# A change to a kernel

A Trainium2 kernel in raw Bass. Each change is traced through the code before it is run; then its result is given, and at the end why.

## The inputs

From the reference program:

~~~python
D_MODEL = 2048
BATCH = 1
SEQ = 256
DEPTH = 2
DEC_BATCH = 8
DEC_SEQ = 8
PAST_LEN = 2048
PAGE_SIZE = 128
N_A_LAYERS = DEPTH // 2
N_B_LAYERS = DEPTH - N_A_LAYERS
HEAD_SIZE_A = 64
N_HEADS_A = D_MODEL // HEAD_SIZE_A
D_DECAY_LORA = max(32, int(round(1.8 * math.sqrt(D_MODEL) / 32)) * 32)
D_AAA_LORA = max(32, int(round(1.8 * math.sqrt(D_MODEL) / 32)) * 32)
HEAD_DIM_B = 128
N_HEADS_B = D_MODEL // HEAD_DIM_B
Q_BLOCK = 128
RMS_EPS = 1e-6
LNX_EPS = 64e-5
kernel_name = "rwkv7_yoco_stickbreaking_step"
_drawn_inputs = setup_inputs
def setup_inputs(seed: int = 0) -> dict:
    key = jax.random.key(seed)
    ks = jax.random.split(key, 32)
    f32 = jnp.float32
    D = D_MODEL
    nrm = lambda i, shape: jax.random.normal(ks[i], shape, f32)
    n_pages = PAST_LEN // PAGE_SIZE
    n_used = DEC_BATCH * n_pages
    n_pool = n_used + max(1, n_used // 4)
    page_table = jax.random.permutation(ks[6], n_pool)[:n_used].reshape(DEC_BATCH, n_pages).astype(jnp.int32)
    return {
        "x_prompt": nrm(0, (BATCH, SEQ, D)),
        "x_sample": nrm(1, (DEC_BATCH, DEC_SEQ, D)),
        "state_shift": nrm(2, (N_A_LAYERS, DEC_BATCH, D)),
        "state_wkv": 0.1 * nrm(3, (N_A_LAYERS, DEC_BATCH, N_HEADS_A, HEAD_SIZE_A, HEAD_SIZE_A)),
        "cache_k": nrm(4, (n_pool, PAGE_SIZE, N_HEADS_B, HEAD_DIM_B)),
        "cache_v": nrm(5, (n_pool, PAGE_SIZE, N_HEADS_B, HEAD_DIM_B)),
        "page_table": page_table,
        "a_norm": 1.0 + 0.02 * nrm(7, (N_A_LAYERS, D)),
        "a_mu": jax.random.uniform(ks[8], (N_A_LAYERS, 6, D), f32),
        "a_w_rkvg": nrm(9, (N_A_LAYERS, 4, D, D)) * D ** -0.5,
        "a_w0": jax.random.uniform(ks[10], (N_A_LAYERS, D), f32, minval=-3.0, maxval=1.0),
        "a_w1": nrm(11, (N_A_LAYERS, D, D_DECAY_LORA)) * D ** -0.5,
        "a_w2": nrm(12, (N_A_LAYERS, D_DECAY_LORA, D)) * 0.1 * D_DECAY_LORA ** -0.5,
        "a_a0": 0.1 * nrm(13, (N_A_LAYERS, D)),
        "a_a1": nrm(14, (N_A_LAYERS, D, D_AAA_LORA)) * D ** -0.5,
        "a_a2": nrm(15, (N_A_LAYERS, D_AAA_LORA, D)) * 0.1 * D_AAA_LORA ** -0.5,
        "a_k_k": 0.85 + 0.05 * nrm(16, (N_A_LAYERS, D)),
        "a_k_a": 1.0 + 0.05 * nrm(17, (N_A_LAYERS, D)),
        "a_r_k": 0.1 * nrm(18, (N_A_LAYERS, N_HEADS_A, HEAD_SIZE_A)),
        "a_lnx_g": 1.0 + 0.02 * nrm(19, (N_A_LAYERS, D)),
        "a_lnx_b": 0.02 * nrm(20, (N_A_LAYERS, D)),
        "a_w_o": nrm(21, (N_A_LAYERS, D, D)) * D ** -0.5,
        "kv_norm": 1.0 + 0.02 * nrm(22, (D,)),
        "w_kv": nrm(23, (D, 2 * D)) * D ** -0.5,
        "b_norm": 1.0 + 0.02 * nrm(24, (N_B_LAYERS, D)),
        "b_w_qg": nrm(25, (N_B_LAYERS, D, 2 * D)) * D ** -0.5,
        "b_logit_bias": jax.random.uniform(ks[28], (N_B_LAYERS, N_HEADS_B), f32, minval=-10.0, maxval=-4.0),
        "b_w_o": nrm(26, (N_B_LAYERS, D, D)) * D ** -0.5,
        "final_norm": 1.0 + 0.02 * nrm(27, (D,)),
    }
def setup_inputs(seed=0):
    import zlib
    import numpy as np
    out = dict(_drawn_inputs(seed))
    spreads = {}
    factors = {'a_w1': 5.793,
     'a_w2': 5.987,
     'a_k_k': 3.556,
     'a_lnx_g': 6.903,
     'a_lnx_b': 6.741,
     'kv_norm': 2.827,
     'b_norm': 8.0,
     'final_norm': 2.828}
    for name, (base, spread) in spreads.items():
        noise = np.random.default_rng([zlib.crc32(name.encode()), seed]).standard_normal(out[name].shape)
        drawn = base * np.exp(spread * noise) if base else spread * noise
        out[name] = __import__('jax').numpy.asarray(drawn.astype(out[name].dtype))
    for name, factor in factors.items():
        out[name] = (out[name] * factor).astype(out[name].dtype)
    return out
~~~

## The kernel

This version passes the check below. Parts that the changes do not touch are left out, as marked.

~~~python
import math
from contextlib import ExitStack
import concourse.bass as bass
from concourse import mybir
F32 = mybir.dt.float32
F32R = mybir.dt.float32r
I32 = mybir.dt.int32
ALU = mybir.AluOpType
ACT = mybir.ActivationFunctionType
P = 128
D = 2048
NM = D // P
SEQ, NB, TS = 256, 8, 8
TOK = SEQ + NB * TS
LORA = 96
NHB, DH = 16, 128
PAGE, NPAGE = 128, 16
L = 64
NCH = SEQ // L
RMS_EPS, LNX_EPS = 1e-6, 64e-5
DECAY = math.exp(-0.5)
SCALE = 1.0 / math.sqrt(DH)
# ... lines 23 to 29 stand in the diff
SPILL = [n for n in PROJ if n not in RESIDUAL] + ["s", "a"]
SP_I = {n: i for i, n in enumerate(SPILL)}
QC = 4
GW = 512
LEAD = 4
class Core:
    pass
def weight_buffers(nc, ctx, c_):
    def sb(name, shape):
        return ctx.enter_context(nc.sbuf_tensor(c_.name(name), shape, F32))
    c_.wraw = sb("wraw", [P, 4, QC, GW])
    c_.stage = sb("stage", [P, 4, TOK])
    c_.sig = sb("sig", [P, 4, TOK])
    c_.xtmp = sb("xtmp", [P, 2, 4, TOK])
    c_.xsq = c_.xtmp[:, 0]
    c_.rs = sb("rs", [P, TOK])
def x_buffers(nc, ctx, c_):
    c_.xhi = ctx.enter_context(nc.sbuf_tensor(c_.name("xhi"), [P, NM, TOK], F32R))
    c_.xlo = ctx.enter_context(nc.sbuf_tensor(c_.name("xlo"), [P, NM, TOK], F32R))
# ... lines 49 to 51 left out
def load_group(c_, sp, n, grp, prior):
    for q in range(4):
        if prior is not None:
            sp.wait_ge(c_.wlo_ready, 4 * prior + q + 1)
        sp.dma_start(c_.wraw[:, q], weight_chunk(c_, n, grp, q)).then_inc(c_.w_in[q], 16)
def store_group(c_, sp, n, grp, g_all, spilled):
    sp.wait_ge(c_.evacuated, 4 * g_all + 4 + LEAD)
    dst = c_.spill[SP_I[PROJ[n]]].rearrange("m p t -> p m t")[:, bass.ds(4 * grp, 4), :]
    sp.dma_start(dst, c_.stage[:]).then_inc(c_.stored, 16)
# ... lines 61 to 74 left out
def pe_projection(c_, pe, n, x_base):
    with pe.Fori(0, 4) as grp:
        g_all = grp + 4 * n
        for q in range(4):
            s = q % 2
            pe.wait_ge(c_.wlo_ready, 4 * g_all + q + 1)
# ... lines 81 to 96 left out
def wait_chunk_used(c_, eng, g_all, q):
    if q < 3:
        eng.wait_ge(c_.chunk_used, 3 * g_all + q + 1)
    else:
        eng.wait_ge(c_.bank_full, 4 * g_all + 4)
# ... lines 102 to 117 left out
    if n is None or PROJ[n] not in GATED:
# ... lines 119 to 123 left out
def dve_evacuate(c_, dve, n, g_all, grp):
# ... lines 125 to 127 left out
    for m in range(4):
# ... lines 129 to 137 left out
        if name in GATED:
            before = 16 * sum(PROJ[i] in GATED for i in range(n))
# ... lines 140 to 158 left out
def act_projection(c_, act, n, prev, roll=None, rolled=None, first=None):
# ... lines 160 to 174 left out
    group(g0, prev, g0 - 1, before_1=last_quarter if rolled is not None else None,
          first=first)
# ... lines 177 to 182 left out
def dve_projection(c_, dve, n, prev, roll=None, rolled=None, source=None, source_now=None, first=None):
# ... lines 184 to 209 left out
def opening(nc, c_, a):
    with ExitStack() as ctx:
        def sb(name, shape, dt=F32):
            return ctx.enter_context(nc.sbuf_tensor(name, shape, dt))
        def sem(name):
            return ctx.enter_context(nc.semaphore(name))
# ... lines 216 to 234 left out
        def quarter(x, q):
            return x[:, 4 * q:4 * q + 4]
# ... lines 237 to 370 left out
    c_.whi = ctx.enter_context(nc.sbuf_tensor(c_.name("whi"), [P, 2, QC, GW], F32R))
    c_.wlo = ctx.enter_context(nc.sbuf_tensor(c_.name("wlo"), [P, 2, QC, GW], F32R))
    c_.psP = ctx.enter_context(nc.psum_tensor(c_.name("psP"), [P, 4, 512], F32))
# ... lines 374 to 407 left out
        self.sem, self.names, self.n, self.seen = sem, {x: i for i, x in enumerate(names)}, len(names), 0
# ... lines 409 to 417 left out
CH = NCH + 1
# ... lines 419 to 434 left out
    while any(place is not None for place, _ in ahead):
# ... lines 436 to 450 left out
class Banks:
# ... lines 452 to 456 left out
    def before(self, name):
        first, out = self.turns.index(name), []
# ... lines 459 to 467 left out
def mask_buffers(nc, ctx, c_):
    def sb(name, shape):
        return ctx.enter_context(nc.sbuf_tensor("rw_" + name, shape, F32))
    c_.masks = ctx.enter_context(nc.semaphore("rw_masks"))
    c_.blk, c_.blkm, c_.I2 = sb("blk", [P, P]), sb("blkm", [P, P]), sb("I2", [P, HS])
    c_.m8 = sb("m8", [P, L])
    c_.mFI, c_.mSI, c_.m3 = sb("mFI", [P, 2, L]), sb("mSI", [P, 2, L]), sb("m3", [P, 3, L])
    c_.keep, c_.mJ = sb("keep", [P, TOK]), sb("mJ", [P, NB // 2])
# ... lines 476 to 525 left out
    c_.n_masks = n[0]
def recurrence(nc, c_, a):
    with ExitStack() as ctx:
        def sem(name):
            return ctx.enter_context(nc.semaphore("rw_" + name))
        def sb(name, shape):
            return ctx.enter_context(nc.sbuf_tensor("rw_" + name, shape, F32))
        F, Q, R = (Stage(nc, ctx, x) for x in "FPR")
# ... lines 534 to 537 left out
        cs, pm, pi, kk, sq, rn, k2, rk, ka = (sb(x, [P, TOK]) for x in
# ... lines 539 to 542 left out
        D, Dt, D2, D2t, D4t, W = (sb(x, [P, CH, L]) for x in ("D", "Dt", "D2", "D2t", "D4t", "W"))
# ... lines 544 to 897 left out
        def _(pe):
# ... lines 899 to 1026 left out
            def run(t):
# ... lines 1028 to 1036 left out
                for name in steps_of("R", "t"):
# ... lines 1038 to 1088 left out
                    else:
# ... lines 1090 to 1109 left out
                        else:
# ... lines 1111 to 1113 left out
                            R.v.wait(pe, f"SA{c}", t)
                            R.t.done(both(ps, [(Vn[j][:, c], rk_[c])]
# ... lines 1116 to 1122 stand in the diff
ZW = P + SEQ
KB = 2
NBLK = NPAGE // KB
# ... lines 1126 to 1132 stand in the diff
AT_LATE = AT_COLS - AT_BIAS
def first_chunk(n):
# ... lines 1135 to 1148 stand in the diff
    if i < 32:
        return CHUNK * i + GAP
    if i < first_chunk(BO):
        return WINDOW + SHARED * (i - 32)
    return ENDING + CHUNK * (i - first_chunk(BO))
def chunk_span(i):
    return SHARED if 32 <= i < first_chunk(BO) else CHUNK
# ... lines 1156 to 1166 stand in the diff
    return SAMPLE + BLOCK * (k + part)
def head_time(h, part=0.0):
    return HEADS + HEAD * (h + part)
def new_time(b, part=0.0):
    return NEWS + NEWLY * (b + part)
# ... lines 1172 to 1175 left out
def trunk(nc, c_, a):
    with ExitStack() as ctx:
        def sb(name, shape, dt=F32):
            return ctx.enter_context(nc.sbuf_tensor("at_" + name, shape, dt))
        def sem(name):
            return ctx.enter_context(nc.semaphore("at_" + name))
        kraw, vraw = sb("kraw", [P, KRING, KB, NHB, PAGE]), sb("vraw", [P, VRING, D])
        stage, xtmp, rs = sb("stage", [P, 4, TOK]), sb("xtmp", [P, 4, TOK]), sb("rs", [P, TOK])
        qS, gS, oN, oS = (sb(x, [P, NHB, NEW]) for x in ("qS", "gS", "oN", "oS"))
# ... lines 1185 to 1187 left out
        pt = sb("pt", [1, NB * NPAGE], I32)
        biasQ = c_.consts[:, 3:4]
        pick = c_.ident[:].rearrange("p (g i q) -> p i g q", g=4, i=4)
        with ExitStack() as ring:
            wraw = ring.enter_context(nc.sbuf_tensor(c_.name("wraw"), [P, 4, QC, GW], F32))
# ... lines 1193 to 1207 stand in the diff
        vn = [sb(f"p_vn{j}", [P, 2, P]) for j in range(3)]
        yp = [sb(f"p_y{j}", [P, SEQ]) for j in range(2)]
# ... lines 1210 to 1213 left out
        pn_z, pn_turn, pn_fin, pn_er = psE[:, 0:NEW], psE[0:NEW, 64:192], psE[:, 192:320], psE[:, 320:448]
        k_in, v_in = [sem(f"k_in{j}") for j in range(2)], [sem(f"v_in{j}") for j in range(2)]
# ... lines 1216 to 1221 stand in the diff
        rc_ready, arg_ready, att_ready = (sem(x) for x in ("rc", "arg", "att"))
        att_turned, st_ready = sem("att_turned"), sem("st")
        o_copied, final_summed, final_out = sem("o_copied"), sem("final_summed"), sem("final_out")
        c_scaled, c_added, c_hi, c_low = (sem(x) for x in ("c_scaled", "c_added", "c_hi", "c_low"))
        n_q, n_vturned, n_vnew = sem("n_q"), sem("n_vturned"), sem("n_vnew")
# ... lines 1227 to 1247 stand in the diff
            return x.rearrange("p (i g q) -> p i g q", i=4, g=4)
        def of_sequence(x, b):
# ... lines 1250 to 1256 left out
        def quarter(x, q):
            return x[:, 4 * q:4 * q + 4]
        block = ctx.enter_context(nc.Block())
        @block.sync
        def _(sp):
            def sample_part(x):
                return c_.spill[SP_I[x]].rearrange("m p t -> p m t")[:, :, SEQ:TOK]
            def page(k, pg):
                return sp.value_load(pt[0:1, bass.ds(NPAGE * (k // NBLK) + KB * (NBLK - 1 - k % NBLK) + pg, 1)])
            def load_chunk(i):
                n, grp, q, g_all = parts(i)
                if i >= 4:
# ... lines 1269 to 1275 stand in the diff
                    sp.wait_ge(scored, k - KRING + 1)
                src = a["cache_k"][bass.ds(page(k, pg), 1), :, :, :].rearrange("o d h s -> (o d) h s")
                sp.dma_start(kraw[:, k % KRING, pg], src).then_inc(k_in[k % 2], 16)
            def load_value(k, pg):
                i = KB * k + pg
                if i >= VRING:
                    sp.wait_ge(valued, i - VRING + 1)
                src = a["cache_v"][bass.ds(page(k, pg), 1), :, :, :].rearrange("o s h d -> (o s) (h d)")
                sp.dma_start(vraw[:, i % VRING], src).then_inc(v_in[k % 2], 16)
# ... lines 1285 to 1302 left out
            def stores():
                for i in range(first_chunk(QP) + 3, first_chunk(BO), 4):
                    n, grp, q, g_all = parts(i)
                    yield evacuation_time(i, 3) + 3.0
                    sp.wait_ge(c_.evacuated, 4 * g_all + 4 + LEAD)
# ... lines 1308 to 1346 stand in the diff
            sp.dma_start(pt[:], a["page_table"].rearrange("(o b) n -> o (b n)", o=1)).then_inc(pt_in, 16)
# ... lines 1348 to 1356 stand in the diff
        def _(pool):
            pool.memset(qp[:], 0.0).then_inc(made, 1)
            def squares(n, j):
                for m in range(12):
                    yield evacuation_time(first_chunk(n) + 4 * (m // 4) + 3, m % 4) + 2.0
                    pool.wait_ge(c_.evacuated, 4 * 4 * n + m + 1 + LEAD)
                    r = c_.resT[:, m]
# ... lines 1364 to 1370 left out
            def queries():
                pool.wait_ge(made, 1)
                for b in range(NB):
                    yield SAMPLE - 4.0 if b == 0 else block_time(NBLK * (b - 1), 1.0)
                    if b == 0:
                        pool.wait_ge(qs_ready, NHB)
                    if b >= 2:
# ... lines 1378 to 1385 stand in the diff
                    yield new_time(b, -0.6)
                    if b >= 2:
                        Nt.wait(pool, "scored", b - 2)
                    pool.tensor_copy(padded(qn[:, b % 2]), by_group(b)).then_inc(n_q, 1)
            def heads():
# ... lines 1391 to 1407 stand in the diff
            act.preload_act_table_set("natural_log_exp_and_others")
            def splits():
                for i in range(NT):
                    yield split_time(i)
                    n, grp, q, g_all = parts(i)
                    act.wait_ge(c_.w_in[q], 16 * g_all + 16)
                    if i >= 2:
                        wait_chunk_used(c_, act, GW0 + (i - 2) // 4, (i - 2) % 4)
                    if i == first_chunk(BO):
# ... lines 1417 to 1423 stand in the diff
                        k = 4 * grp + m
                        act.wait_ge(c_.bank_full, 4 * g_all + m + 1)
                        if m == 0:
                            act.wait_ge(c_.stored, spilled_before(G2) + 16 * grp)
# ... lines 1428 to 1432 left out
            def norm(n, j):
                last = first_chunk(n) + 15
                for m in range(12, NM):
                    yield evacuation_time(last, m % 4) + 0.6
                    act.wait_ge(c_.evacuated, 4 * 4 * n + m + 1 + LEAD)
                    if m >= 14:
                        act.wait_ge(acc_ready, 4 * j + m - 13)
                    act.activation(sq[1 + m % 2], c_.resT[:, m], ACT.Square).then_inc(act_sq, 1)
                yield evacuation_time(last, 3) + 2.5
                act.wait_ge(summed, j + 1)
                act.activation(rs[:], psM[:, 0:TOK], ACT.Ln, bias=c_.consts[:, 0:1], scale=1.0 / D).then_inc(c_.ln_ready, 1)
# ... lines 1444 to 1457 stand in the diff
                    yield block_time(k, 0.42)
# ... lines 1459 to 1471 left out
            def turned():
                for k in range(NK):
# ... lines 1474 to 1477 left out
                    act.activation(st[:, k % 2].rearrange("p t r -> p (t r)"), psT[:, 0:BK], ACT.Copy).then_inc(st_ready, 1)
                    if k % NBLK == NBLK - 1:
# ... lines 1480 to 1484 left out
                        act.activation(osb[:], psO[:], ACT.Copy).then_inc(o_copied, 1)
            def combined():
                for b in range(NB):
                    yield combine_time(b) + 1.0
                    act.wait_ge(c_added, b + 1)
                    act.activation(of_sequence(c_.xhi, SEQ // TS + b), of_sequence(oS, b), ACT.Copy).then_inc(c_hi, 1)
            def news():
                yield NEWS - 3.0
                act.wait_ge(n_vturned, 1)
                act.activation(vnew[:, 0:D // 4], psP[0:NEW, 2], ACT.Copy).then_inc(n_vnew, 1)
                act.activation(vnew[:, D // 4:D // 2], psP[0:NEW, 3], ACT.Copy).then_inc(n_vnew, 1)
                act.wait_ge(n_vturned, 2)
                act.activation(vnew[:, D // 2:3 * D // 4], psP[0:NEW, 2], ACT.Copy).then_inc(n_vnew, 1)
                act.activation(vnew[:, 3 * D // 4:D], psP[0:NEW, 3], ACT.Copy).then_inc(n_vnew, 1)
                for b in range(NB):
                    yield new_time(b, 0.15)
                    Nv.wait(act, "z", b)
                    if b:
                        Na.wait(act, "er", b - 1)
# ... lines 1504 to 1524 left out
            def heads():
                for h in range(NHB):
                    yield head_time(h, 0.4)
                    act.wait_ge(p_vturned, h + 1)
                    if h >= 3:
                        act.wait_ge(p_valued, h - 2)
                    act.activation(vn[h % 3][:].rearrange("p t d -> p (t d)"), psB[:, 0:SEQ], ACT.Copy).then_inc(p_vn, 1)
# ... lines 1532 to 1540 left out
            def heads_weights():
                for h in range(NHB):
# ... lines 1543 to 1549 left out
                    act.activation(attT[:], psA[:, 0:ZW], ACT.Copy).then_inc(p_attT, 1)
            def heads_out():
                for h in range(NHB):
                    yield head_time(h, 2.5)
                    act.wait_ge(p_y, h + 1)
                    act.activation(c_.xhi[:, h, 0:SEQ], yp[h % 2][:], ACT.Copy).then_inc(p_hi, 1)
            def ending():
                for m in range(NM):
# ... lines 1558 to 1563 left out
                    v = VEC["final_norm"] * NM + m
                    act.activation(c_.resT[:, m], c_.resT[:, m], ACT.Copy, scale=c_.vec[:, v:v + 1]).then_inc(y_scaled, 1)
            side_by_side(splits(), gates(), norm(WO, 0), operands(), sample(), turned(), combined(), news(), heads(),
                         heads_weights(), heads_out(), norm(BO, 1), ending())
        @block.vector
# ... lines 1569 to 1575 stand in the diff
            def evacuations():
                for i in range(3, NT, 4):
                    n, grp, q, g_all = parts(i)
                    name = PROJ[n]
                    for m in range(4):
                        yield evacuation_time(i, m) + (1.6 if name == "g2" else 0.0)
                        dve.wait_ge(c_.bank_full, 4 * g_all + m + 1)
                        ps, k = psP[:, m, 0:TOK], 4 * grp + m
                        if name in RESIDUAL:
                            dve.tensor_tensor(c_.resT[:, k], ps, c_.resT[:, k], ALU.add).then_inc(c_.evacuated, 1)
                            continue
                        if name == "q":
                            dve.tensor_scalar(qS[:, k], psP[:, m, SEQ:TOK], SCALE, None, ALU.mult).then_inc(qs_ready, 1)
                        if name == "g2":
                            dve.wait_ge(sig_ready, k + 1)
                            dve.tensor_tensor(stage[:, m], ps, stage[:, m], ALU.mult).then_inc(c_.evacuated, 1)
                            continue
                        if m == 0:
                            dve.wait_ge(c_.stored, spilled_before(n) + 16 * grp)
                        dve.tensor_copy(stage[:, m], ps).then_inc(c_.evacuated, 1)
            def norm(n, j):
                last = first_chunk(n) + 15
                for m in range(12, NM):
                    yield evacuation_time(last, m % 4) + 1.1
                    if m == 12:
                        dve.wait_ge(pool_acc, 12 * (j + 1))
                    else:
# ... lines 1603 to 1626 stand in the diff
                    yield block_time(k, 0.36)
                    dve.wait_ge(scored, k + 1)
# ... lines 1629 to 1642 left out
                    dve.tensor_tensor(z_, z_, w_, ALU.subtract).then_inc(arg_ready, 1)
# ... lines 1644 to 1648 left out
            def combined():
                for b in range(NB):
# ... lines 1651 to 1654 left out
                    dve.tensor_tensor(o, o, of_sequence(gS, b), ALU.mult).then_inc(c_scaled, 1)
# ... lines 1656 to 1659 left out
                    dve.tensor_tensor(of_sequence(c_.xlo, SEQ // TS + b), o, of_sequence(c_.xhi, SEQ // TS + b),
                                      ALU.subtract).then_inc(c_low, 1)
            def news():
                for b in range(NB):
# ... lines 1664 to 1683 left out
                    if b == 0:
                        dve.wait_ge(gs_in, 16)
# ... lines 1686 to 1689 left out
            def heads():
                for h in range(NHB):
                    z_ = zp[h % 3]
                    yield head_time(h, 0.2)
                    dve.wait_ge(p_scored, h + 1)
# ... lines 1695 to 1709 left out
                    dve.tensor_tensor(z_[:], z_[:], rp[:], ALU.subtract).then_inc(p_arg, 1)
            def heads_out():
                for h in range(NHB):
                    yield head_time(h, 2.1)
                    dve.wait_ge(p_valued, h + 1)
                    dve.wait_ge(p_g_in[h % GRING], 16 * (h // GRING + 1))
                    if h >= 2:
                        dve.wait_ge(p_low, h - 1)
                    dve.tensor_tensor(yp[h % 2][:], psB[:, 0:SEQ], G[h % GRING][:], ALU.mult).then_inc(p_y, 1)
                    yield head_time(h, 2.7)
                    dve.wait_ge(p_hi, h + 1)
# ... lines 1721 to 1733 stand in the diff
        def _(pe):
            def projections():
                for i in range(NT):
                    n, grp, q, g_all = parts(i)
                    for m in range(4):
# ... lines 1739 to 1748 stand in the diff
                        if q == 0:
                            pe.wait_ge(c_.evacuated, 4 * g_all + m - 3 + LEAD)
                        for k in range(QC):
# ... lines 1752 to 1757 stand in the diff
                        if q == 3:
                            last.then_inc(c_.bank_full, 1)
                    if q < 3:
                        last.then_inc(c_.chunk_used, 1)
            def norm(n, j):
                yield evacuation_time(first_chunk(n) + 15, 3) + 2.0
                pe.wait_ge(acc_ready, 4 * (j + 1))
                if j:
                    pe.wait_ge(final_out, NB)
# ... lines 1767 to 1782 left out
            def turns():
                for k in range(NK):
# ... lines 1785 to 1804 left out
                    if k % NBLK == NBLK - 1:
                        yield block_time(k, 2.2)
                        pe.wait_ge(o_copied, b + 1)
                        if b == 0:
                            pe.wait_ge(c_.rs_ready, 2)
# ... lines 1810 to 1813 left out
                                             osb[:, i * P:(i + 1) * P], pick[:, i], start=True, stop=True)
                        last.then_inc(final_summed, 1)
# ... lines 1816 to 1822 stand in the diff
                    last = pe.transpose(psP[0:NEW, 2 + h // 4 % 2, P * (h % 4):P * (h % 4) + P], vS[:, h], c_.ident[:])
                    if h % 8 == 7:
                        last.then_inc(n_vturned, 1)
                for b in range(NB):
                    yield new_time(b)
# ... lines 1828 to 1843 left out
                    if b:
                        Na.wait(pe, "osn", b - 1)
# ... lines 1846 to 1849 left out
                    Na.wait(pe, "er", b)
                    Nt.done(pe.matmul(pn_er, er[:], c_.ident[:], start=True, stop=True), "spread")
                    yield new_time(b, 0.78)
                    Na.wait(pe, "osn", b)
                    for i in range(4):
                        last = pe.matmul(pn_fin[:, 32 * i:32 * i + 32].rearrange("p (g q) -> p g q", g=4),
                                         osn[:, i * P:(i + 1) * P], pick[:, i], start=True, stop=True)
                    Nt.done(last, "picked")
            def heads():
                for h in range(NHB):
                    j = h % 2
                    yield head_time(h)
# ... lines 1862 to 1868 stand in the diff
                        pe.wait_ge(p_attT, h - 1)
                    pe.matmul(psA[:, 0:P], Q[j][:, 0:P], K[j][:, 0:P], start=True, stop=True)
                    pe.matmul(psA[:, P:ZW], Q[j][:, P:SEQ], K[j][:, 0:SEQ], start=True, stop=True).then_inc(p_scored, 1)
                    yield head_time(h, 0.25)
                    pe.wait_ge(p_v_in[j], times(h))
# ... lines 1874 to 1879 left out
                    last.then_inc(p_vturned, 1)
            def heads_values():
                for h in range(NHB):
                    yield head_time(h, 1.6)
                    pe.wait_ge(p_att, h + 1)
                    pe.wait_ge(p_z, min(h + 2, NHB))
# ... lines 1886 to 1891 left out
                    pe.wait_ge(p_vn, min(h + 2, NHB))
                    pe.matmul(psB[:, 0:P], v[:, 0], attT[:, 0:P], start=True, stop=True)
                    pe.matmul(psB[:, P:SEQ], v[:, 0], attT[:, P:2 * P], start=True, stop=False)
                    pe.matmul(psB[:, P:SEQ], v[:, 1], attT[:, 2 * P:ZW], start=False, stop=True).then_inc(p_valued, 1)
            side_by_side(projections(), norm(WO, 0), sample(), turns(), news(), heads(), heads_values(), norm(BO, 1))
def program(nc, a):
    c_ = Core()
    with ExitStack() as ctx:
        def sb(name, shape, dt=F32):
            return ctx.enter_context(nc.sbuf_tensor(name, shape, dt))
        def sem(name):
            return ctx.enter_context(nc.semaphore(name))
# ... lines 1904 to 1909 left out
        c_.name = name
        c_.W = a["weights"]
        c_.spill = [a["o_" + x] if x in ("kk", "kv") else
                    nc.dram_tensor("spill_" + x, [NM, P, TOK], F32, kind="Internal").ap() for x in SPILL]
        c_.ident = sb("ident", [P, P])
        c_.ones = sb("ones", [P, P])
        c_.consts = sb("consts", [P, 4])
        c_.vec = sb("vec", [P, NM * len(VECS)])
        c_.resT = sb("resT", [P, NM, TOK])
        x_buffers(nc, ctx, c_)
        c_.wlo_ready = sem("wlo_ready")
        c_.whi_ready = sem("whi_ready")
        c_.evacuated = sem("evacuated")
        c_.stored = sem("stored")
        c_.bank_full = sem("bank_full")
        c_.chunk_used = sem("chunk_used")
        c_.sig_ready = sem("sig_ready")
        c_.xtmp_ready = sem("xtmp_ready")
        c_.xhi_ready = sem("xhi_ready")
        c_.x_ready = sem("x_ready")
        c_.ln_ready = sem("ln_ready")
        c_.rs_ready = sem("rs_ready")
        c_.w_in = [sem(f"w_in{q}") for q in range(4)]
# ... lines 1933 to 2008 left out
~~~

## The check

Each version is built for the chip and then run in the instruction-level simulator with its race detector on. The run must end, and the outputs must be finite and agree with the reference within bounds. A version can fail by a data race, a semaphore race, a deadlock, NaN or inf, wrong values, a read of memory that it has not written, or a refusal by the build. The simulator fills memory that was never written with NaN and refuses most reads of bytes that still belong to an earlier tile.

## Change 1, to the kernel above

~~~diff
--- before.py
+++ after.py
@@ -23,7 +23,7 @@
 VECS = ["a_norm", "kv_norm", "b_norm", "final_norm", "mu0", "mu1", "mu2", "mu3", "mu4", "mu5",
         "w0", "a0", "k_k", "k_a", "r_k", "lnx_g", "lnx_b"]
 VEC = {n: i for i, n in enumerate(VECS)}
-PROJ = ["r", "k", "v", "g", "wo", "q", "g2", "kk", "kv", "bo"]
+PROJ = ["r", "k", "v", "g", "wo", "q", "kk", "kv", "g2", "bo"]
 PB = {n: i for i, n in enumerate(PROJ)}
 GATED = ("g", "g2")
 RESIDUAL = ("wo", "bo")
@@ -1116,7 +1116,7 @@
                                           + ([(ST[c - 1][:], ar[:, c, 1])] if c else [])
                                           + [(SA[c][:], rb[c])]), name)
             stages(front, products, run)
-WO, QP, G2, KP, VP, BO = (PB[x] for x in ("wo", "q", "g2", "kk", "kv", "bo"))
+WO, QP, KP, VP, G2, BO = (PB[x] for x in ("wo", "q", "kk", "kv", "g2", "bo"))
 GW0 = 4 * WO
 NT = 16 * (BO - WO + 1)
 MASKED = -1e30
@@ -1126,7 +1126,7 @@
 BK = KB * PAGE
 NEW = NB * TS
 NK = NB * NBLK
-KRING, VRING, GRING = 2, 3, 4
+KRING, VRING, HRING, GRING = 2, 3, 4, 6
 AT_BIASQ, AT_BIAS, AT_MASK = 0, 2, 2 + NHB
 AT_NEW = AT_MASK + ZW
 AT_COLS = AT_NEW + 2 * NEW - TS
@@ -1135,14 +1135,14 @@
     return 16 * (n - WO)
 def parts(i):
     return WO + i // 16, i % 16 // 4, i % 4, GW0 + i // 4
-CHUNK, SHARED = 7.0, 12.7
+CHUNK, SHARED = 7.0, 13.4
 GAP = 10.0
-BLOCK = 12.2
+BLOCK = 12.0
 WINDOW = 32 * CHUNK + GAP
 SAMPLE = WINDOW + 8.0
-HEADS, HEAD = WINDOW + 48 * SHARED + 22.0, 7.6
-NEWS, NEWLY = HEADS + 4.0, 15.0
-ENDING = SAMPLE + BLOCK * (NK + 2.6)
+HEADS, HEAD = WINDOW + 48 * SHARED + 4.0, 7.8
+NEWS, NEWLY = HEADS + 4.0, 12.0
+ENDING = SAMPLE + BLOCK * (NK + 1.8)
 def chunk_time(i):
     if i < 16:
         return CHUNK * i
@@ -1156,11 +1156,19 @@
 def split_time(i):
     first = first_chunk(BO)
     if first <= i < first + 2:
-        return ENDING - 30.0 + 5.0 * (i - first)
+        return head_time(NHB - 1, 2.9) + 2.2 * (i - first)
     return chunk_time(i - 1) + 0.2
+def low_time(i):
+    if i == 16:
+        return evacuation_time(15, 3) + 1.8
+    return split_time(i) + 2.4
 def load_time(i):
     first = first_chunk(BO)
-    return max(split_time(i - 4) + 5.0, ENDING - 50.0 if i >= first else 0.0) + 0.01 * (i % 4)
+    if first <= i < first + 2:
+        return new_time(NB, 0.4) + 0.1 * (i - first)
+    if first + 2 <= i < first + 4:
+        return head_time(NHB - 1, 0.5) + 0.1 * (i - first)
+    return low_time(i - 4) + 2.6 + 0.01 * (i % 4)
 def evacuation_time(i, m):
     return chunk_time(i) + chunk_span(i) * (m + 1) / 4 + 0.3
 def block_time(k, part=0.0):
@@ -1193,15 +1201,15 @@
             whi = ring.enter_context(nc.sbuf_tensor(c_.name("whi"), [P, 2, QC, GW], F32R))
             wlo = ring.enter_context(nc.sbuf_tensor(c_.name("wlo"), [P, 2, QC, GW], F32R))
         kN, vS = sb("kN", [P, NHB, NEW]), sb("vS", [P, NHB, NEW])
-        vnew, qn = sb("vnew", [NEW, D]), sb("qn", [P, 2, 4, 160])
-        z_n, w_n, st_n = sb("z_new", [P, NEW]), sb("w_new", [P, NEW]), sb("st_new", [NEW, P])
-        er, osn = sb("er", [P, P]), sb("o_new", [P, 512])
+        vnew = sb("vnew", [NEW, D])
+        Q, K, V = ([sb(f"p_{x}{j}", [P, SEQ]) for j in range(HRING)] for x in "qkv")
         late = sb("late", [P, AT_LATE])
-        n_cols = 2 * NHB * NEW + D + 2 * 4 * 160 + 2 * NEW + P + P + 512 + AT_LATE
-        sb("pad", [P, 4 * QC * GW - n_cols])
+        z_n, w_n = sb("z_new", [P, NEW]), sb("w_new", [P, NEW])
+        sb("pad", [P, 2 * QC * GW - 3 * HRING * SEQ - AT_LATE - 2 * NEW])
         bias, mask, new_mask = (late[:, x - AT_BIAS:y - AT_BIAS] for x, y in
                                 ((AT_BIAS, AT_MASK), (AT_MASK, AT_NEW), (AT_NEW, AT_COLS)))
-        Q, K, V = ([sb(f"p_{x}{j}", [P, SEQ]) for j in range(2)] for x in "qkv")
+        qn, st_n = sb("qn", [P, 2, 4, 160]), sb("st_new", [NEW, P])
+        er, osn = sb("er", [P, P]), sb("o_new", [P, 512])
         zp = [sb(f"p_z{j}", [P, ZW]) for j in range(3)]
         G = [sb(f"p_g{j}", [P, SEQ]) for j in range(GRING)]
         zadd, wp, rp, attT = (sb("p_" + x, [P, ZW]) for x in ("zadd", "w", "rc", "attT"))
@@ -1216,6 +1224,7 @@
         pt_in, fixed_in, late_in, made = sem("pt_in"), sem("fixed_in"), sem("late_in"), sem("made")
         kn_in, vs_in, gs_in = sem("kn_in"), sem("vs_in"), sem("gs_in")
         pool_sq, pool_acc, act_sq, acc_ready, summed = (sem(x) for x in ("pool_sq", "pool_acc", "act_sq", "acc", "summed"))
+        first_hi, first_x = sem("first_hi"), sem("first_x")
         qs_ready, sig_exp, sig_ln, sig_ready = (sem(x) for x in ("qs_ready", "sig_exp", "sig_ln", "sig_ready"))
         q_ready, scored, valued, z_ready = (sem(x) for x in ("q_ready", "scored", "valued", "z_ready"))
         abs_ready, exp_ready, ln_ready, sp_ready = (sem(x) for x in ("abs", "exp", "ln", "sp"))
@@ -1227,21 +1236,21 @@
         Nt, Na, Nv = (Marks(sem("new_" + x), names.split()) for x, names in
                        (("t", "scored turned valued spread picked"), ("a", "abs exp ln att er st osn"),
                         ("v", "z sp rc arg o gate")))
-        p_q_in, p_k_in, p_v_in = ([sem(f"p_{x}_in{j}") for j in range(2)] for x in "qkv")
+        p_q_in, p_k_in, p_v_in = ([sem(f"p_{x}_in{j}") for j in range(HRING)] for x in "qkv")
         p_g_in = [sem(f"p_g_in{j}") for j in range(GRING)]
         p_scored, p_vturned, p_turned, p_valued = (sem(x) for x in ("p_scored", "p_vturned", "p_turned", "p_valued"))
         p_zadd, p_z, p_sp, p_rc, p_arg, p_y = (sem(x) for x in ("p_zadd", "p_z", "p_sp", "p_rc", "p_arg", "p_y"))
         p_abs, p_exp, p_ln, p_vn, p_att, p_attT = (sem(x) for x in ("p_abs", "p_exp", "p_ln", "p_vn", "p_att", "p_attT"))
         p_hi, p_low = sem("p_hi"), sem("p_low")
-        y_scaled, y_ready, y_stored = sem("y_scaled"), [sem(f"y_ready{q}") for q in range(4)], sem("y_stored")
+        y_scaled, y_normed, y_ready, y_stored = (sem(x) for x in ("y_scaled", "y_normed", "y_ready", "y_stored"))
         acc, sq = xtmp[:, 0], [xtmp[:, 1 + j] for j in range(3)]
         all_split = 4 * (GW0 + 20)
-        kv_done = 4 * (GW0 + 20)
-        kv_out = 4 * (GW0 + 20) + LEAD
+        heads_from = 4 * (GW0 + 20)
+        banks_free = 4 * (GW0 + 20) + LEAD
         def spilled_before(n):
             return 16 * (16 + 4 * (n - QP)) + 1
         def times(h):
-            return 16 * (h // 2 + 1)
+            return 16 * (h // HRING + 1)
         def by_lane(x, b):
             return x[:, :, TS * b:TS * b + TS].rearrange("p (g i) q -> p i g q", i=4)
         def lanes(x):
@@ -1269,7 +1278,9 @@
                     sp.wait_ge(c_.wlo_ready, 4 * GW0 + i - 3)
                 if i == first_chunk(BO):
                     Nv.wait(sp, "gate", NB - 1)
+                elif i == first_chunk(BO) + 2:
                     sp.wait_ge(p_z, NHB)
+                    sp.wait_ge(p_vturned, NHB)
                 sp.dma_start(wraw[:, q], weight_chunk(c_, n, grp, q)).then_inc(c_.w_in[q], 16)
             def load_key(k, pg):
                 if k >= KRING:
@@ -1308,39 +1319,34 @@
                     dst = c_.spill[SP_I[PROJ[n]]].rearrange("m p t -> p m t")[:, 4 * grp:4 * grp + 4, :]
                     sp.dma_start(dst, stage[:]).then_inc(c_.stored, 16)
             def news():
-                yield chunk_time(first_chunk(KP)) + 20.0
-                sp.wait_ge(c_.stored, spilled_before(KP))
-                sp.dma_start(gS[:], sample_part("g2")).then_inc(gs_in, 16)
-                yield split_time(first_chunk(BO) - 1) + 6.0
+                yield low_time(first_chunk(BO) - 1) + 2.6
                 sp.wait_ge(c_.wlo_ready, all_split)
-                sp.wait_ge(c_.stored, spilled_before(VP))
+                sp.wait_ge(c_.stored, spilled_before(G2))
                 sp.dma_start(late[:], a["at_fixed"][:, AT_BIAS:AT_COLS]).then_inc(late_in, 16)
                 sp.dma_start(kN[:], sample_part("kk")).then_inc(kn_in, 16)
-                yield HEADS - 6.0
+                sp.dma_start(vS[:], sample_part("kv")).then_inc(vs_in, 16)
+                yield HEADS + 16.0
                 sp.wait_ge(c_.stored, spilled_before(BO))
-                sp.dma_start(vS[:], sample_part("kv")).then_inc(vs_in, 16)
+                sp.dma_start(gS[:], sample_part("g2")).then_inc(gs_in, 16)
             def heads():
                 for h in range(NHB):
-                    j = h % 2
-                    yield max(head_time(h - 2, 0.3), HEADS - 8.0)
-                    if h == 0:
-                        sp.wait_ge(c_.bank_full, kv_done)
-                        sp.wait_ge(c_.stored, spilled_before(VP))
-                    if h >= 2:
-                        sp.wait_ge(p_scored, h - 1)
+                    j = h % HRING
+                    yield max(head_time(h - HRING, 0.4), low_time(first_chunk(BO) - 1) + 2.7)
+                    if h >= HRING:
+                        sp.wait_ge(p_scored, h - HRING + 1)
+                        sp.wait_ge(p_vturned, h - HRING + 1)
                     sp.dma_start(Q[j][:], c_.spill[SP_I["q"]][h][:, 0:SEQ]).then_inc(p_q_in[j], 16)
                     sp.dma_start(K[j][:], c_.spill[SP_I["kk"]][h][:, 0:SEQ]).then_inc(p_k_in[j], 16)
-                    yield max(head_time(h - 2, 0.5), HEADS - 5.0)
-                    if h == 0:
-                        sp.wait_ge(c_.stored, spilled_before(BO))
-                    if h >= 2:
-                        sp.wait_ge(p_vturned, h - 1)
                     sp.dma_start(V[j][:], c_.spill[SP_I["kv"]][h][:, 0:SEQ]).then_inc(p_v_in[j], 16)
             def gates():
                 for h in range(NHB):
-                    yield max(head_time(h - GRING, 2.5), HEADS - 4.0)
+                    yield max(head_time(h - GRING, 2.3), HEADS + 16.5 if h >= 4 * 3 else HEADS - 1.0)
+                    if h == 0:
+                        sp.wait_ge(c_.bank_full, heads_from)
                     if h >= GRING:
                         sp.wait_ge(p_y, h - GRING + 1)
+                    elif h % 4 == 0:
+                        sp.wait_ge(c_.stored, spilled_before(G2) + 16 * (h // 4 + 1))
                     sp.dma_start(G[h % GRING][:], c_.spill[SP_I["g2"]][h][:, 0:SEQ]).then_inc(p_g_in[h % GRING], 16)
             for i in range(4):
                 load_chunk(i)
@@ -1348,9 +1354,12 @@
             sp.dma_start(c_.consts[:, 2:4], a["at_fixed"][:, AT_BIASQ:AT_BIAS]).then_inc(fixed_in, 16)
             sp.wait_ge(pt_in, 16)
             side_by_side(weights(), pages(), stores(), news(), heads(), gates())
-            for q in range(4):
-                sp.wait_ge(y_ready[q], 1)
-                sp.dma_start(quarter(a["o_y"], q), quarter(c_.resT, q)).then_inc(y_stored, 16)
+            for m0, m1 in ((0, 4), (4, 8), (8, 11), (11, NM)):
+                if m1 < NM:
+                    sp.wait_ge(y_normed, m1)
+                else:
+                    sp.wait_ge(y_ready, 5)
+                sp.dma_start(a["o_y"][:, m0:m1], c_.resT[:, m0:m1]).then_inc(y_stored, 16)
             sp.wait_ge(y_stored, 64)
             sp.wait_ge(c_.stored, spilled_before(BO))
         @block.gpsimd
@@ -1378,8 +1387,8 @@
                         pool.wait_ge(scored, NBLK * (b - 1))
                     pool.tensor_copy(padded(qp[:, b % 2]), by_group(b)).then_inc(q_ready, 1)
             def news():
-                yield split_time(first_chunk(BO) - 1) + 6.0
-                pool.wait_ge(c_.wlo_ready, all_split)
+                yield HEADS - 1.0
+                pool.wait_ge(c_.bank_full, heads_from)
                 pool.memset(qn[:], 0.0).then_inc(made, 1)
                 pool.wait_ge(made, 2)
                 for b in range(NB):
@@ -1391,17 +1400,18 @@
                 for h in range(NHB):
                     yield head_time(h, -0.6)
                     if h == 0:
-                        pool.wait_ge(c_.bank_full, kv_done)
+                        pool.wait_ge(c_.bank_full, heads_from)
                         pool.wait_ge(late_in, 16)
                     else:
                         pool.wait_ge(p_z, h)
                     pool.tensor_tensor(zadd[:], mask, bias[:, h:h + 1].to_broadcast([P, ZW]), ALU.add).then_inc(p_zadd, 1)
             def ending():
-                yield ENDING + 16 * CHUNK + 4.0
-                pool.wait_ge(c_.rs_ready, 3)
-                pool.wait_ge(y_scaled, NM)
-                y = quarter(c_.resT, 3)
-                pool.tensor_tensor(y, y, rs[:].unsqueeze(1).to_broadcast([P, 4, TOK]), ALU.mult).then_inc(y_ready[3], 1)
+                for m in range(11, NM):
+                    yield ENDING + 16 * CHUNK + 5.0
+                    if m == 11:
+                        pool.wait_ge(c_.rs_ready, 3)
+                        pool.wait_ge(y_scaled, NM)
+                    pool.tensor_tensor(c_.resT[:, m], c_.resT[:, m], rs[:], ALU.mult).then_inc(y_ready, 1)
             side_by_side(squares(WO, 0), queries(), news(), heads(), squares(BO, 1), ending())
         @block.scalar
         def _(act):
@@ -1417,7 +1427,7 @@
                         act.wait_ge(p_low, NHB)
                     act.activation(whi[:, i % 2], wraw[:, q], ACT.Copy).then_inc(c_.whi_ready, 1)
             def gates():
-                for i in range(first_chunk(G2) + 3, first_chunk(KP), 4):
+                for i in range(first_chunk(G2) + 3, first_chunk(BO), 4):
                     n, grp, q, g_all = parts(i)
                     for m in range(4):
                         yield evacuation_time(i, m)
@@ -1444,14 +1454,18 @@
                 act.wait_ge(c_.ln_ready, j + 2)
                 act.activation(rs[:], rs[:], ACT.Exp, scale=-0.5).then_inc(c_.rs_ready, 1)
             def operands():
-                for q in range(4):
-                    yield chunk_time(16 + q) - 4.0
-                    act.wait_ge(c_.xtmp_ready, 4 * (16 + q + 1))
-                    act.activation(quarter(c_.xhi, q), xtmp[:], ACT.Copy).then_inc(c_.xhi_ready, 1)
-                for q in range(4):
-                    yield chunk_time(first_chunk(KP) - 3 + q) + 3.6
-                    act.wait_ge(c_.xtmp_ready, 4 * (20 + q + 1))
-                    wait_chunk_used(c_, act, 4 * G2 + 3, q)
+                for j in range(16, 28):
+                    q, before = j % 4, (QP, QP, KP, G2)[j // 4 - 3]
+                    if j == 16:
+                        for m in range(4):
+                            yield chunk_time(16) - 4.5 + 0.6 * m
+                            act.wait_ge(c_.xtmp_ready, 4 * 16 + m + 1)
+                            act.activation(c_.xhi[:, m], xtmp[:, m], ACT.Copy).then_inc(c_.xhi_ready if m == 3 else first_hi, 1)
+                        continue
+                    yield (chunk_time(16 + q) - 4.0 if j < 20 else chunk_time(first_chunk(before) - 3 + q) + 3.6)
+                    act.wait_ge(c_.xtmp_ready, 4 * (j + 1))
+                    if j >= 20:
+                        wait_chunk_used(c_, act, 4 * before - 1, q)
                     act.activation(quarter(c_.xhi, q), xtmp[:], ACT.Copy).then_inc(c_.xhi_ready, 1)
             def sample():
                 for k in range(NK):
@@ -1569,7 +1583,7 @@
         def _(dve):
             def splits():
                 for i in range(NT):
-                    yield split_time(i) + 2.4
+                    yield low_time(i)
                     q = i % 4
                     dve.wait_ge(c_.whi_ready, 4 * GW0 + i + 1)
                     dve.tensor_tensor(wlo[:, i % 2], wraw[:, q], whi[:, i % 2], ALU.subtract).then_inc(c_.wlo_ready, 1)
@@ -1603,24 +1617,34 @@
                         dve.wait_ge(acc_ready, 4 * j + m - 12)
                     dve.wait_ge(act_sq, 4 * j + m - 11)
                     dve.tensor_tensor(acc, acc, sq[1 + m % 2], ALU.add).then_inc(acc_ready, 1)
-            def operand(j, q, gain):
-                if j > 16:
+            def scaled(m, gain):
+                v = VEC[gain] * NM + m
+                dve.scalar_tensor_tensor(out=xtmp[:, m % 4], in0=c_.resT[:, m], scalar=c_.vec[:, v:v + 1], in1=rs[:],
+                                         op0=ALU.mult, op1=ALU.mult).then_inc(c_.xtmp_ready, 1)
+            def operands():
+                for m in range(5):
+                    yield chunk_time(16) - 5.5 + 0.6 * m
+                    if m == 0:
+                        dve.wait_ge(c_.rs_ready, 2)
+                    if m < 4:
+                        scaled(m, "b_norm")
+                    if 1 <= m < 4:
+                        dve.wait_ge(first_hi, m)
+                        dve.tensor_tensor(c_.xlo[:, m - 1], xtmp[:, m - 1], c_.xhi[:, m - 1],
+                                          ALU.subtract).then_inc(first_x, 1)
+                    elif m == 4:
+                        dve.wait_ge(c_.xhi_ready, 17)
+                        dve.tensor_tensor(c_.xlo[:, 3], xtmp[:, 3], c_.xhi[:, 3], ALU.subtract).then_inc(c_.x_ready, 1)
+                for j in range(17, 28):
+                    q, before, gain = j % 4, (QP, QP, KP, G2)[j // 4 - 3], "kv_norm" if 20 <= j < 24 else "b_norm"
+                    yield (chunk_time(16 + q) - 6.0 if j < 20 else chunk_time(first_chunk(before) - 3 + q) + 1.0)
                     dve.wait_ge(c_.x_ready, j)
-                for m in range(4 * q, 4 * q + 4):
-                    v = VEC[gain] * NM + m
-                    dve.scalar_tensor_tensor(out=xtmp[:, m % 4], in0=c_.resT[:, m], scalar=c_.vec[:, v:v + 1], in1=rs[:],
-                                             op0=ALU.mult, op1=ALU.mult).then_inc(c_.xtmp_ready, 1)
-                dve.wait_ge(c_.xhi_ready, j + 1)
-                dve.tensor_tensor(quarter(c_.xlo, q), xtmp[:], quarter(c_.xhi, q), ALU.subtract).then_inc(c_.x_ready, 1)
-            def operands():
-                for q in range(4):
-                    yield chunk_time(16 + q) - 6.0
-                    if q == 0:
-                        dve.wait_ge(c_.rs_ready, 2)
-                    operand(16 + q, q, "b_norm")
-                for q in range(4):
-                    yield chunk_time(first_chunk(KP) - 3 + q) + 1.0
-                    operand(20 + q, q, "kv_norm")
+                    if j == 17:
+                        dve.wait_ge(first_x, 3)
+                    for m in range(4 * q, 4 * q + 4):
+                        scaled(m, gain)
+                    dve.wait_ge(c_.xhi_ready, j + 1)
+                    dve.tensor_tensor(quarter(c_.xlo, q), xtmp[:], quarter(c_.xhi, q), ALU.subtract).then_inc(c_.x_ready, 1)
             def sample():
                 for k in range(NK):
                     z_, w_ = z[:, k % 2], w[:, k % 2]
@@ -1721,13 +1745,12 @@
                     dve.tensor_tensor(c_.xlo[:, h, 0:SEQ], yp[h % 2][:], c_.xhi[:, h, 0:SEQ],
                                       ALU.subtract).then_inc(p_low, 1)
             def ending():
-                for q in range(3):
+                for m in range(11):
                     yield ENDING + 16 * CHUNK + 5.0
-                    dve.wait_ge(c_.rs_ready, 3)
-                    dve.wait_ge(y_scaled, 4 * q + 4)
-                    y = quarter(c_.resT, q)
-                    dve.tensor_tensor(y, y, rs[:].unsqueeze(1).to_broadcast([P, 4, TOK]),
-                                      ALU.mult).then_inc(y_ready[q], 1)
+                    if m == 0:
+                        dve.wait_ge(c_.rs_ready, 3)
+                    dve.wait_ge(y_scaled, m + 1)
+                    dve.tensor_tensor(c_.resT[:, m], c_.resT[:, m], rs[:], ALU.mult).then_inc(y_normed, 1)
             side_by_side(splits(), evacuations(), norm(WO, 0), operands(), sample(), finals(), combined(), news(), heads(),
                          heads_out(), norm(BO, 1), ending())
         @block.tensor
@@ -1739,10 +1762,8 @@
                         yield chunk_time(i) + chunk_span(i) * m / 4
                         if m == 0:
                             pe.wait_ge(c_.wlo_ready, 4 * GW0 + i + 1)
-                            if n in (QP, G2):
-                                pe.wait_ge(c_.x_ready, 16 + q + 1)
-                            elif n in (KP, VP):
-                                pe.wait_ge(c_.x_ready, 20 + q + 1)
+                            if n in (QP, KP, VP, G2) and i != 16:
+                                pe.wait_ge(c_.x_ready, {QP: 16, KP: 20, VP: 20, G2: 24}[n] + q + 1)
                             elif i == first_chunk(BO):
                                 pe.wait_ge(p_low, NHB)
                                 pe.wait_ge(c_low, NB)
@@ -1752,6 +1773,8 @@
                             kc = QC * q + k
                             wh, wl = (x[:, i % 2, k, m * P:(m + 1) * P] for x in (whi, wlo))
                             out = psP[:, m, 0:TOK]
+                            if i == 16 and m == 0:
+                                pe.wait_ge(first_x if k < 3 else c_.x_ready, k + 1 if k < 3 else 17)
                             pe.matmul(out, wh, c_.xhi[:, kc, :], start=(kc == 0), stop=False)
                             pe.matmul(out, wh, c_.xlo[:, kc, :], start=False, stop=False)
                             last = pe.matmul(out, wl, c_.xhi[:, kc, :], start=False, stop=(kc == NM - 1))
@@ -1816,7 +1839,7 @@
             def news():
                 yield NEWS - 5.0
                 pe.wait_ge(vs_in, 16)
-                pe.wait_ge(c_.evacuated, kv_out)
+                pe.wait_ge(c_.evacuated, banks_free)
                 for h in range(NHB):
                     if h == 8:
                         pe.wait_ge(n_vnew, 2)
@@ -1862,7 +1885,7 @@
                     pe.wait_ge(p_q_in[j], times(h))
                     pe.wait_ge(p_k_in[j], times(h))
                     if h == 0:
-                        pe.wait_ge(c_.evacuated, kv_out)
+                        pe.wait_ge(c_.evacuated, banks_free)
                     if h:
                         pe.wait_ge(p_z, h)
                     if h >= 2:
~~~

### Trace

1. Hunks in order.
- PROJ: g2 moves behind kk and kv. The indices become q=5, kk=6, kv=7, g2=8, bo=9, and SPILL and SP_I follow.
- Constants: `KRING, VRING, HRING, GRING = 2, 3, 4, 6`, plus new schedule times, `low_time` and `load_time`.
- Allocation: Q, K and V become four buffers each and move, with `late`, `z_n` and `w_n`, into the first half of the old weight area. `qn`, `st_n`, `er` and `osn` move into the second half.
- Semaphores: `first_hi`, `first_x` and `y_normed` are added, `y_ready` becomes one semaphore, and `p_q_in`, `p_k_in`, `p_v_in` get HRING entries. `times(h)` divides by HRING.
- SP: `load_chunk` waits, `news`, `heads` and `gates` loads, and the output stores.
- Pool: `news` wait, `heads` wait, and `ending` for m=11..15.
- ACT: `gates` range, and `operands` for j=16..27.
- DVE: split time, `operands`, and `ending` for m=0..10.
- PE: x waits in `projections`, and renamed counts in `news` and `heads`.

2. Order of projections. `first_chunk(BO)` is 80. `operands` uses `(QP, QP, KP, G2)[j // 4 - 3]`: j=16..19 gives QP, 20..23 gives KP, 24..27 gives G2. At j=20 ACT waits for chunk use in group `4 * KP - 1`, the last group of q, before overwriting xhi. At j=24 it waits on the last group of kv. PE waits `{QP: 16, KP: 20, VP: 20, G2: 24}[n] + q + 1`, which is 21 for kk's first quarter and 25 for g2's. These match the x_ready counts.

3. The split first quarter. DVE scales m=0 into `xtmp[:, 0]`, ACT copies it and raises `first_hi` to 1, and DVE subtracts after `first_hi >= 1`, raising `first_x` to 1. PE at i=16, m=0 waits `first_x >= k + 1` for k=0,1,2 and `x_ready >= 17` for k=3. Could j=17 overwrite xtmp early? It waits `x_ready >= 17` and `first_x >= 3`, so all four subtracts have finished.

4. Space. The old weight area is 8192 + 4096 + 4096 = 16384 columns. kN and vS take 2048 and vnew 2048, filling wraw slots 0 and 1. Q, K, V take 3*4*256 = 3072; AT_LATE is 522 - 2 = 520; z_n and w_n take 128. The pad is 4096 - 3720 = 376, positive. The second half holds 2048 (qn, st_n, er, osn) + 1152 (zp) + 1536 (G) + 1536 + 768 + 512 = 7552 of 8192 columns. It fits in the old footprint.

5. Entry to the overlay. SP `news` waits `wlo_ready >= all_split` at `low_time(79) + 2.6`, and the first Q load is at +2.7 or later on the same SP stream. All reads of wraw are then done. The same place waits `stored >= spilled_before(G2)`, covering q, kk and kv, so the Q, K and V sources are in DRAM.

6. Exit from the overlay. Chunk 80 waits for the last "gate" mark, so kN, vS and vnew are done. Chunk 82, which lands on Q, K, V and `late`, waits `p_z >= 16` and `p_vturned >= 16`. ACT's first write of whi waits `p_low >= 16`. These close.

7. G ring. Heads 0 and 4 wait for g2 groups 1 and 2 to be stored. Is head 8, which waits only on `p_y`, missing its store wait? Its time is head_time(2, 2.3) = HEADS + 33.5, after `news` at HEADS + 16 has waited `stored >= spilled_before(BO)` on SP. This closes. The DVE reader indexes `h % GRING` and waits `16 * (h // GRING + 1)`, which agrees.

8. Q, K, V ring, writer side. SP has `j = h % HRING`, thus slot h % 4, and increments `p_q_in[j]`. Head 2 goes to `Q[2]`, head 3 to `Q[3]`, head 4 to `Q[0]`. Head 4's load waits `p_scored >= 1` and `p_vturned >= 1`, meaning that head 0 is finished.

9. Reader side. In PE `heads` the printed line is `j = h % 2`, just before `yield head_time(h)`. The hunk there starts after that yield, at `pe.wait_ge(p_q_in[j], times(h))`, and changes only `kv_out` to `banks_free`; the hunk before it has the same offset of 23 lines. So the reader keeps two slots while `times(h)` divides by 4.

10. Trips by hand. h=0: slot 0, wait 16, right. h=1: slot 1, wait 16, right. h=2: j=0, `times(2)` = 16, already met by head 0's load, and the matmul reads `Q[0]` and `K[0]` instead of `Q[2]` and `K[2]`. h=3 reads slot 1 likewise. h=4: slot 0, wait 32, head 4's own load. h=6: slot 0, wait 32, head 4's data again. h=15: slot 1, wait 64, which loads 1, 5, 9, 13 supply, so nothing hangs. Slots 2 and 3 are never read by these matmuls.

11. Is PE's read for head 2 ordered against SP's load of head 4 into `Q[0]`? SP waits only for `p_scored >= 1` and `p_vturned >= 1`, which head 0 gives. PE at h=2 waits `p_q_in[0] >= 16`, not 32, and `p_z >= 2`, which follows head 1's scores. By these waits neither side waits for the other. The Trainium skill's DMA page gives the completion semaphore's full count as the ordering, and 16 here is only the earlier load's. No earlier SP wait needs head 2's scoring. The same kind of waits recurs for heads 3 and 5, 6 and 8, 7 and 9.

12. V. PE waits `p_v_in[j]` with the same j. The transposes are in left-out lines, so their index is not relied on; Q and K suffice.

13. Ending. DVE multiplies m=0..10 and Pool m=11..15, disjoint columns. The stores wait `y_normed` 4, 8, 11 and `y_ready` 5, and four stores give the 64 waited for. Pool touches only SBUF operands. This is sound.

14. Weighing. The stale `j = h % 2` makes heads 2, 3, 6, 7 and others score with another head's Q and K, so wrong values are certain if the run finishes. Before the outputs are compared, the waits of step 11 do not order DMA writes of heads 4 and 5 against PE reads of `Q[0]`, `K[0]`, `Q[1]` and `K[1]`, which the race detector should meet first. A data race is forecast, with wrong values as the second possibility.

Verdict before the run: it fails with a data race (chance of passing: 2 in 100).

### Result

The version failed with a data race.

~~~text
RaceCondition: Single-core race (core 0)
READ(at_p_k0) without proper synchronization with prior op WRITE(at_p_k0) that updates at_p_k_in0 to 48, but this READ only waited on at_p_k_in0 >= 32. The prior op is SDMA packets on HWDGE queue of SP (qSPDynamicHW) engines 0,1,2,3,4,5,6,7,8,9,10,11,12,13,14,15 (#606 on engine 0).
Prior Instruction I-14835 :  SP DMACopy out=[dt.float32@at_p_k0_set:[[256, 128], [1, 256]]] in=[dt.float32@o_kk_set+327680:[[320, 128], [1, 256]]] queue=qSPDynamicHW mode=Copy oob_is_err=True cce_op=AluOpType.bypass single_packet=False ant_dge_precooked=True  update:S[at_p_k_in0]+=16
Current Instruction I-24882 :  PE Matmult wait:S[at_p_attT]>=5 out=[dt.float32@psP__set:[[2048, 128], [1, 128]]] in=[dt.float32@at_p_k0_set:[[256, 128], [1, 128]], dt.float32@at_p_q0_set:[[256, 128], [1, 128]]] start_tensor_calc=True stop_tensor_calc=True tile_size=(128, 128) tile_position=(0, 0) 
~~~

## Trying a fix

Steps 9 to 11 found this. The write of at_p_k0 at o_kk offset 327680 is head 8 (8 * 40960), taking at_p_k_in0 to 48; the Matmult with at_p_attT>=5 is head 6, which `j = h % 2` sends to slot 0 after only 32.

~~~diff
--- before.py
+++ after.py
@@ -1881,5 +1881,5 @@
             def heads():
                 for h in range(NHB):
-                    j = h % 2
+                    j = h % HRING
                     yield head_time(h)
                     pe.wait_ge(p_q_in[j], times(h))
~~~

Head 6 now reads slot 2 after 32, its own load, and head 8 reads slot 0 after 48. SP reloads a slot only after `p_scored` and `p_vturned` pass its last head, so reads and writes are ordered both ways. No count or space total changes. The left-out V transposes likely use the same `j`. The remaining risk is a fault later in the run, such as the use of `gS` in `combined` or the ending, that this race hid. Chance of passing: 86 in 100.

The patched version passed the check.

The run confirms that `j = h % HRING` clears the reported race and that no later fault stops the check. That the left-out V transposes use the same `j` was a guess. Their lines are not printed, but outputs that agree mean that they read the slots which the loader fills. The patched version was not run on a chip. The patch cures the fault, adds no wait and gives up nothing of the change; the printed code shows no other place to mend.

## Why change 1 failed

The deciding rule is that, where each slot of a ring has its own semaphore, a slot's reader must take both its index and its count from the ring depth that the loader uses. For DMA writes the Trainium skill's DMA page makes the completion semaphore the ordering.

Before the change, loader and reader both used two slots, and the loader's `p_scored, h - 1` protected each slot of Q and K, as `p_vturned, h - 1` did for V.

A chip would be harmed too: by the code, heads 2 and 3 read the wrong slots on any schedule (not run).

The trace in hindsight. Steps 8 to 11 decided it: the loader over four slots, the unchanged `j = h % 2`, and the missing order. Step 11 already lists the reported pair, "6 and 8".

Step 14 expected the DMA writes of "heads 4 and 5" to be what "the race detector should meet first"; the report names head 8's K load against head 6's read. The printed waits alone do not order head 2's read and head 4's load either; why they were not reported first is not shown.

Recounted and right: the 376-column pad, the 7552 columns, HEADS + 33.5, and the waits 16, 32 and 64. Step 12 did not rely on the V transposes, which stand in left-out lines, and said so. Step 6 places chunk 82 wrongly: slot 2 of `wraw` is 2048 columns, which the four Q and four K buffers fill, so V and `late` lie under chunk 83. The waits still cover them, because SP issues chunk 83 after chunk 82. Step 1 has `late`, `z_n` and `w_n` moving into the first half of the weight area; by the old `n_cols` and pad they already stood there, and they move only within it. The wrong Q and K come from the same line, so the patched version lacks them; the failing run stopped at head 6, before its outputs were compared.

To carry over. When a ring of buffers and semaphores is deepened, check that every reader's slot index takes the new depth along with the loader's index and the wait count; here one unchanged `j = h % 2` read other heads' slots, with waits that still passed.
